# A change to a kernel

A Trainium2 kernel in raw Bass. Each change is traced through the code before it is run; then its result is given, and at the end why.

## The inputs

From the reference program:

~~~python
D_MODEL = 2048
BATCH = 1
SEQ = 256
DEPTH = 1
GRID_W = 64
CTX_LEN = 256
RWKV_HEADS = 16
RWKV_HEAD_DIM = 64
RWKV_WIDTH = RWKV_HEADS * RWKV_HEAD_DIM
DECAY_LORA = 96
ICL_LORA = 96
GATE_LORA = 64
RWKV_GN_EPS = 64e-5
GLA_HEADS = 4
GLA_KEY_DIM = 128
GLA_VAL_DIM = 256
GLA_QK_WIDTH = GLA_HEADS * GLA_KEY_DIM
GLA_V_WIDTH = GLA_HEADS * GLA_VAL_DIM
GLA_GATE_LORA = 16
GLA_TAU = 16.0
GLA_CHUNK = 64
GLA_NORM_EPS = 1e-5
D_FF_RAW = -(-8 * D_MODEL // 3)
D_FF = -(-D_FF_RAW // 256) * 256
NORM_EPS = 1e-6
RWKV_SPLITS = (RWKV_WIDTH, RWKV_WIDTH, RWKV_WIDTH, DECAY_LORA, DECAY_LORA, ICL_LORA, ICL_LORA, GATE_LORA)
GLA_SPLITS = (GLA_QK_WIDTH, GLA_QK_WIDTH, GLA_V_WIDTH, GLA_V_WIDTH, GLA_GATE_LORA, GLA_GATE_LORA)
RWKV_IN = sum(RWKV_SPLITS)
MIX_IN = RWKV_IN + sum(GLA_SPLITS)
N_IN = MIX_IN + 2 * D_MODEL
kernel_name = 'hybrid_rwkv7_gla_gated_dit_block'
~~~

The reference program's inputs, by name, type and shape:

~~~text
x: float32 [1, 256, 2048]
c: float32 [1, 2048]
ctx: float32 [1, 256, 2048]
c_ctx: float32 [2048]
ada_w: float32 [1, 2048, 12288]
ada_b: float32 [1, 12288]
norm_pre_mix: float32 [1, 2048]
norm_post_mix: float32 [1, 2048]
norm_pre_ffn: float32 [1, 2048]
norm_post_ffn: float32 [1, 2048]
w_in: float32 [1, 2048, 10720]
shift_mu: float32 [1, 3520]
rwkv_w0: float32 [1, 2, 1024]
rwkv_w2: float32 [1, 2, 96, 1024]
rwkv_a0: float32 [1, 2, 1024]
rwkv_a2: float32 [1, 2, 96, 1024]
rwkv_g2: float32 [1, 64, 1024]
rwkv_k_k: float32 [1, 1024]
rwkv_k_a: float32 [1, 1024]
rwkv_r_k: float32 [1, 16, 64]
rwkv_ln_g: float32 [1, 1024]
rwkv_ln_b: float32 [1, 1024]
w_rwkv_up: float32 [1, 1024, 2048]
gla_alpha_up: float32 [1, 2, 16, 512]
gla_alpha_b: float32 [1, 2, 512]
gla_norm_g: float32 [1, 1024]
w_gla_up: float32 [1, 1024, 2048]
w_out: float32 [1, 2048, 2048]
ffn_w_gate: float32 [1, 2048, 5632]
ffn_w_up: float32 [1, 2048, 5632]
ffn_w_down: float32 [1, 5632, 2048]
~~~

## The kernel

This version passes the check below. Parts that the changes do not touch are left out, as marked.

~~~python
import math
from contextlib import ExitStack
import concourse.bass as bass
from concourse import mybir
D = 2048
SEQ = 256
CTX = 256
GRID_W = 64
GRID_H = SEQ // GRID_W
RH, RD = 16, 64
RW = RH * RD
LORA = 96
# ... lines 13 to 17 left out
P = 128
KT = D // P
TOK = CTX + SEQ
RWKV_IN = 3 * RW + 4 * LORA + GLORA
MIX_IN = RWKV_IN + 2 * GQW + 2 * GVW + 2 * GLR
PAIRS = RW // P
C = 64
# ... lines 25 to 56 left out
KH = 8
# ... lines 58 to 63 left out
def hybrid_block(nc, A, out):
# ... lines 65 to 93 left out
    def alloc(stack, name, shape, dt=f32):
        return stack.enter_context(nc.sbuf_tensor(name, shape, dt))
# ... lines 96 to 98 left out
    with top:
# ... lines 100 to 110 left out
        class Raw:
# ... lines 112 to 118 left out
            def close(self):
# ... lines 120 to 184 left out
        def bodies(eng, n, body, peel):
            first = 1 if peel else 0
# ... lines 187 to 226 left out
def phase_inputs(nc, A, env):
    alloc, psum, sem, col = (env[k] for k in ("alloc", "psum", "sem", "col"))
# ... lines 229 to 248 left out
        q, at = COL[name], 0
# ... lines 250 to 282 left out
    with ExitStack() as st:
# ... lines 284 to 299 left out
        def low(eng, k, done_sem):
# ... lines 301 to 306 left out
        with nc.Block() as block:
# ... lines 308 to 330 left out
            def _(sp):
                for n, (to, src) in enumerate(tokens):
                    sp.dma_start(to, src).then_inc(s_xt[n], 16)
# ... lines 334 to 345 left out
            def _(pe):
                pe.wait_ge(s_const, 3)
                def turn(n):
                    pe.wait_ge(s_xt[n], 16)
                    for g in range(4):
                        b = 4 * n + g
                        if b >= 2:
                            pe.wait_ge(s_fm, b - 1)
                        for f in range(4):
                            last = pe.transpose(p_xT[b % 2][:, f * P:(f + 1) * P],
                                                tokens[n][0][:, (4 * g + f) * P:(4 * g + f + 1) * P], ident[:])
                        last.then_inc(s_xT, 1)
# ... lines 358 to 393 left out
            def _(act):
                act.wait_ge(s_const, 1)
                for tile, row, n, w, src in pieces:
                    act.dma_start(prow[row:row + n, tile, 0:w], src).then_inc(s_prow, 16)
# ... lines 398 to 494 left out
def phase_w_in(nc, A, env):
    alloc, psum, sem, Ring = (env[k] for k in ("alloc", "psum", "sem", "Ring"))
# ... lines 497 to 506 left out
    with ExitStack() as st:
        ring = Ring(st, "p", env["raw"], LATE * P // 512 * 4)
        stage = alloc(st, "stage", [P, 2, 2, TOK])
        late = LateModulation(st, env, A)
        low = alloc(st, "p_low", [P, 2, SEQ])
# ... lines 512 to 532 left out
        with nc.Block() as block:
            @block.sync
            def _(sp):
                def body(seg, i, before, prev):
                    for m in range(4):
                        src = w[:, KH * (m % 2):KH * (m % 2) + KH, bass.ds(i * 512 + (seg[0] + 256 * (m // 2)), 256)]
# ... lines 539 to 550 left out
            def _(act):
# ... lines 552 to 558 left out
                def store(seg, i, before, g, back=0):
                    act.wait_ge(s_evac, i * 2 + (2 * (before - back) + g + 1))
                    act.dma_start(px[bass.ds(i * 4 + (seg[3] + 2 * g - 4 * back), 2), :, toks(seg)]
                                  .rearrange("f p t -> p f t"), stage[:, g, :, toks(seg)]).then_inc(s_out[g], 16)
# ... lines 563 to 591 left out
            def _(dve):
                def copy(seg, i, before, g, back=0):
# ... lines 594 to 598 left out
                    if seg[2]:
                        if g or not start(i, b):
                            dve.wait_ge(s_evac, i * 2 + (2 * b + g))
                        dve.tensor_copy(low[:], both[:, :, SEQ:]).then_inc(s_low, 1)
                        dve.wait_ge(s_low, i * 2 + (2 * (wide_before(before) - back) + g + 1))
                        dve.tensor_tensor(stage[:, g, :, CTX:], both[:, :, 0:SEQ], low[:], ALU.add).then_inc(s_evac, 1)
                    else:
                        dve.tensor_copy(stage[:, g], both).then_inc(s_evac, 1)
# ... lines 607 to 631 left out
                for n, wide in enumerate(LORA_WIDE):
# ... lines 633 to 641 left out
                    dve.tensor_copy(stage[0:wide, n % 2, 0, :], pp[n % 2][0:wide, 0:TOK]).then_inc(s_evac, 1)
# ... lines 643 to 676 left out
LATE_STEPS = {0: [(1, 0, 0, cg) for cg in range(2)],
# ... lines 678 to 683 left out
class LateModulation:
    def __init__(self, st, env, A):
        assert sorted(LATE_ORDER) == [(k, cg) for k in range(KT) for cg in range(LATE_N * P // LATE_CW)]
        alloc, sem = env["alloc"], env["sem"]
# ... lines 688 to 696 left out
    def steps(self, seg, i, lo, hi, back=0):
        key = W_IN_SEGMENTS.index(seg)
        c = len(LATE_STEPS[key])
        for j in range(lo, min(hi, c)):
            per, kk, step, cg = LATE_STEPS[key][j]
# ... lines 702 to 706 left out
    def load(self, eng, seg, i, lo, hi, back=0):
# ... lines 708 to 725 left out
class Gates:
# ... lines 727 to 729 left out
        nc, alloc = env["nc"], env["alloc"]
# ... lines 731 to 735 left out
        alloc, sem = env["alloc"], env["sem"]
        self.first, self.tiles, self.banks = first, tiles, banks
        self.stage = alloc(st, f"{tag}_gate_stage", [P, self.STAGES, SEQ])
# ... lines 739 to 742 left out
    def close(self):
# ... lines 744 to 747 left out
        at = MIX_IN + P * (self.first + t)
        eng.dma_start(self.raw[:, t % 2].rearrange("p (k n) -> p k n", k=KT), self.w[:, :, at:at + P])\
           .then_inc(self.landed[t % 2], 16)
    def multiply(self, pe, at, count):
        for m in range(at, at + count):
            t, k = m // KT, m % KT
            nb = len(self.banks)
            if k == 0:
                if t >= nb:
                    pe.wait_ge(self.copied, t - nb + 1)
                pe.wait_ge(self.landed[t % 2], 16 * ((self.first + t) // 2 + 1))
# ... lines 759 to 762 left out
    def copy(self, act, t):
# ... lines 764 to 767 left out
        act.activation(self.stage[:, s], self.banks[t % len(self.banks)][:, 0:SEQ], ACT.Copy).then_inc(self.copied, 1)
# ... lines 769 to 775 left out
def phase_rwkv_pre(nc, A, out, env):
    alloc, psum, sem, col, px = (env[k] for k in ("alloc", "psum", "sem", "col", "px"))
# ... lines 778 to 802 left out
    with ExitStack() as st:
# ... lines 804 to 836 left out
        with nc.Block() as block:
# ... lines 838 to 921 left out
            def _(act):
                act.wait_ge(s_lx, 80)
                for n in range(5):
                    act.activation(lmid[:, n], lpad[:, n, :, 1:SEQ + 1], ACT.Copy,
# ... lines 926 to 931 left out
                def middle(j):
# ... lines 933 to 936 left out
                    for n, m in enumerate((PAIRS + j, 2 * PAIRS + j)):
                        act.activation(mid[:, b, n], pad[:, b, n, :, 1:SEQ + 1], ACT.Copy,
                                       scale=one_minus_mu[:, m:m + 1])
                    act.activation(rmid[:, b, :], rpad[:, b, 1:SEQ + 1], ACT.Copy, scale=one_minus_mu[:, j:j + 1])\
                       .then_inc(s_mk, 1)
                def gate(j):
# ... lines 943 to 945 left out
                    act.activation(post[:, j % 2, 1, :], pgate, ACT.Copy).then_inc(s_post, 1)
# ... lines 947 to 973 left out
            def _(pe):
# ... lines 975 to 977 left out
                for j in range(PAIRS):
                    b = j % 2
                    at = slice(j * P, (j + 1) * P)
# ... lines 981 to 1058 left out
def phase_rwkv_scan(nc, A, out, env, y_sum, yb, raw):
    alloc, psum, sem = (env[k] for k in ("alloc", "psum", "sem"))
    shared_d, r_d, dir_d, yb_d = (env[k] for k in ("shared_d", "r_d", "dir_d", "yb_d"))
    U8 = PAIRS
    GROW = 5
    names = {}
    def sm(name, d):
        if (name, d) not in names:
# ... lines 1067 to 1073 stand in the diff
        def pair_of(name, shape, dt=f32):
            return [alloc(st, f"{name}_{x}", [P] + shape, dt) for x in "fb"]
        kkv = pair_of("kkv", [2, U8, C])
        rc = pair_of("rc", [U8, C])
        ldr = pair_of("ldr", [3, U8, C])
        b = pair_of("b", [U8, C])
        e2 = pair_of("e2", [U8, C + 1])
        es = pair_of("es", [U8, C])
# ... lines 1082 to 1089 stand in the diff
        t2, r2 = [[t[:, :, n, :] for t in t2r2] for n in range(2)]
        r1 = pair_of("r1", [U8, C])
        rhs = pair_of("rhs", [U8, C])
        vt = pair_of("vt", [U8, C])
        s1t = pair_of("s1t", [U8, C])
        s2t = pair_of("s2t", [U8, C])
        u = pair_of("u", [U8, C])
        S = pair_of("S", [U8, C])
        e_end = pair_of("e_end", [U8])
        keep = alloc(st, "keep", [P, U8 * C])
        refs = alloc(st, "refs", [P, 2])
        pa = [psum(st, f"pa{d}", 2 * U8 * C) for d in range(2)]
        pb = [psum(st, f"pb{d}", 2 * U8 * C) for d in range(2)]
        BANK = 512
        gates = env["gates"].begin(st, env, "s", 2 * KT - Gates.SCAN, Gates.SCAN,
                                   [pb[1][:, n * BANK:(n + 1) * BANK] for n in range(2)])
        STRICT, INCL, LOWER, LEVEL = range(4)
        HEAD = [slice(0, C), slice(C, P)]
        def flat(t):
            return t[:].rearrange("p u c -> p (u c)")
        def quads(t):
            return t.rearrange("p (b u) c -> p b u c", b=2)
        def by_parity(t):
            return t.rearrange("p (u b) c -> p b u c", b=2)
        def over_units(t):
            return t.unsqueeze(1).unsqueeze(1).broadcast_to([P, 2, U8 // 2, C])
        def mask(n, d):
            return over_units(masks[:, d, n, :])
        def narrow(p, part=0):
            at = part * (BANK // 2)
            return p[:].rearrange("p (b x) -> p b x", b=2)[:, :, at:at + BANK // 2].rearrange("p b (u c) -> p b u c", c=C)
# ... lines 1121 to 1128 left out
        def by_token(p, j, h, part=0):
            at = h * BANK + part * (BANK // 2) + (j // 2) * C
            return p[HEAD[j % 2], at:at + C]
        def by_token_pair(p, j, h, n):
            at = h * BANK + (j // 2) * 2 * C
# ... lines 1134 to 1141 stand in the diff
            return c >= CTX // C
        def first_latent(c):
            return c == CTX // C
# ... lines 1145 to 1148 left out
        def run(step):
            def go(name, at, *which):
                if at and name in step:
                    step[name](*at, *which)
            go("prepare", HALVES[0])
            for n in range(len(HALVES) + 2):
                d = n % 2
                now = HALVES[n] if n < len(HALVES) else None
# ... lines 1157 to 1159 left out
                early = now and latent(now[0]) and last
                go("grow", lev, 0)
                go("stage", lev, 1)
                go("rhs", last)
                go("prepare1", now)
                go("grow", lev, 1)
                go("stage", lev, 2)
                go("u", last)
                go("from_state", last)
                go("prepare2", now)
                go("grow", lev, 2)
                go("stage", lev, 3)
                if early:
                    go("prepare", ahead)
                go("output", last)
                go("prepare3", now)
                go("state", last)
                go("ends", now)
                go("grow", lev, 3)
                go("stage", lev, 4)
                go("scores1", now)
# ... lines 1181 to 1187 stand in the diff
                    go("prepare", ahead)
                go("own_part", lev)
                go("inverse", lev)
        with nc.Block() as block:
            @block.sync
            def _(sp):
                for c, d in HALVES:
# ... lines 1195 to 1198 left out
                    sp.dma_start(ldr[d][:].rearrange("p a u t -> p (a u) t"), dir_d[d, :, :, at:at + C])\
# ... lines 1200 to 1202 left out
                    if c == 0 and d == 0:
                        sp.dma_start(masks[:], A["scan_masks"]).then_inc(sm("masks", 0), 16)
# ... lines 1205 to 1216 left out
            def _(dve):
                dve.memset(keep[:], 1.0).then_inc(sm("init", 0), 1)
                dve.wait_ge(sm("init", 0), 1)
                dve.memset(keep[:].rearrange("p (u c) -> p u c", u=U8)[:, :, 0:1], 0.0).then_inc(sm("init", 0), 1)
                for n, v in ((0, REF), (1, -REF)):
                    dve.memset(refs[:, n:n + 1], v).then_inc(sm("init", 0), 1)
# ... lines 1223 to 1234 stand in the diff
                    dve.wait_ge(sm("in", d), c * 16 + 16)
                    if c:
                        dve.wait_ge(sm("e_end", d), c)
                    dve.tensor_tensor_scan(out=flat(b[d])[:, rev], data0=keep[:],
                                           data1=ldr[d][:, 0].rearrange("p u c -> p (u c)")[:, rev], initial=0.0,
                                           op0=ALU.mult, op1=ALU.add).then_inc(sm("b", d), 1)
                def prepare1(c, d):
                    dve.wait_ge(sm("es", d), c + 1)
                    dve.tensor_tensor(ldr[d][:, 1:3], ldr[d][:, 1:3], es[d][:].unsqueeze(1).broadcast_to([P, 2, U8, C]),
                                      ALU.mult).then_inc(sm("s12", d), 1)
                def prepare2(c, d):
# ... lines 1246 to 1249 left out
                    dve.tensor_tensor(q12[d][:, :, 0, :], kkv[d][:, 0], decays(d, 1), ALU.mult).then_inc(sm("q1", d), 1)
                def prepare3(c, d):
                    if not latent(c):
                        return
                    dve.wait_ge(sm("rin", d), c * 16 - 48)
# ... lines 1255 to 1277 stand in the diff
                    dve.tensor_tensor(t2r2[d][:, :, 0:n, :], paired(pa[d])[:, :, 0:n, :],
                                      masks[:, d, STRICT:STRICT + n, :].unsqueeze(1).broadcast_to([P, U8, n, C]), ALU.mult)\
                       .then_inc(sm("t2", d), 1)
                    if latent(c):
                        dve.wait_ge(sm("r1s", d), c - 3)
# ... lines 1283 to 1301 stand in the diff
                                             in1=quads(half_eye[:]), op0=ALU.mult, op1=ALU.add)\
                       .then_inc(sm("inverse", d), 1)
                def state(c, d):
# ... lines 1305 to 1307 left out
                    dve.tensor_tensor(by_parity(S[d][:]), by_parity(S[d][:]), narrow(pa[d], 1), ALU.add).then_inc(sm("sadd", d), 1)
                    dve.wait_ge(sm("sadd", d), c + 1)
                    dve.wait_ge(sm("e_end", d), c + 1)
                    dve.tensor_tensor(S[d][:], S[d][:], e_end[d][:].unsqueeze(2).broadcast_to([P, U8, C]), ALU.mult)\
                       .then_inc(sm("S", d), 1)
                def output(c, d):
                    if not adds(c):
                        return
                    yat = y_sum[:, :, at_token(c, d):at_token(c, d) + C]
                    dve.wait_ge(sm("y", d), c - 3)
# ... lines 1318 to 1327 stand in the diff
                        act.wait_ge(sm("s12", d), c)
                    act.activation(es[d][:], b[d][:], ACT.Exp, bias=refs[:, 1:2], scale=-1.0).then_inc(sm("es", d), 1)
                    if c:
# ... lines 1331 to 1341 left out
                def output(c, d):
# ... lines 1343 to 1346 left out
                    act.activation(by_parity(yat), narrow(pb[d]), ACT.Copy).then_inc(sm("ycopy", d), 1)
                def tokens(c, d):
                    act.wait_ge(sm("vtr", d), c + 1)
                    act.activation(quads(vt[d][:]), narrow(pb[d]), ACT.Copy).then_inc(sm("vt", d), 1)
                def flips(c, d):
                    act.wait_ge(sm("s1tr", d), c + 1)
                    act.activation(quads(s1t[d][:]), narrow(pa[d]), ACT.Copy).then_inc(sm("s1t", d), 1)
# ... lines 1354 to 1366 stand in the diff
                def u_step(c, d):
                    act.wait_ge(sm("u", d), c + 1)
                    act.activation(quads(u[d][:]), narrow(pa[d]), ACT.Copy).then_inc(sm("uc", d), 1)
                run(dict(prepare=prepare, ends=ends, output=output,
                         tokens=tokens, flips=flips, stage=stage, close=close, rhs=rhs_copy, u=u_step))
# ... lines 1372 to 1377 left out
                pool.wait_ge(sm("gla_hi", 0), 1)
                pool.tensor_tensor(yb[:, 1], g[:], b32(yb[:, 0]), ALU.subtract).then_inc(sm("gla_lo", 0), 1)
                pool.wait_ge(sm("gla_lo", 0), 1)
# ... lines 1381 to 1387 stand in the diff
                def feat(t, j, h):
                    return t[HEAD[h], j, :]
                def tok(t, j, h):
                    return t[HEAD[j % 2], U8 // 2 * h + j // 2, :]
                def flip(t, j, h):
                    return t[HEAD[j % 2], j // 2 * 2 + h, :]
                def odd_last(t, j, h):
                    return t[HEAD[h], U8 // 2 * (j % 2) + j // 2, :]
                def held(l):
                    return tok if l % 2 else odd_last
                def scores1(c, d):
# ... lines 1399 to 1404 left out
                    if latent(c) and not first_latent(c):
                        if adds(c - 1):
                            pe.wait_ge(sm("ysum", d), 1)
# ... lines 1408 to 1416 stand in the diff
                        pe.wait_ge(sm("sadd", d), c)
                    if latent(c):
                        pe.wait_ge(sm("q2", d), c - 3)
                    for j, h in UNITS:
                        last = pe.matmul(by_token_pair(pa[d], j, h, n), feat(ldr[d][:, 2], j, h),
# ... lines 1422 to 1428 stand in the diff
                        last.then_inc(sm("r1s", d), 1)
                def turn_all(p, t, d):
                    for j in range(0, U8, 2):
                        at = (j // 4) * BANK + (j // 2 % 2) * P
                        last = pe.transpose(p[d][:, at:at + P], t[:, j:j + 2, :].rearrange("p u c -> p (u c)"), eye[:])
# ... lines 1434 to 1440 stand in the diff
                def flips(c, d):
                    pe.wait_ge(sm("t2", d), c + 1)
                    turn_all(pa, ldr[d][:, 1], d).then_inc(sm("s1tr", d), 1)
                    pe.wait_ge(sm("vt", d), c + 1)
                    turn_all(pb, ldr[d][:, 2], d).then_inc(sm("s2tr", d), 1)
                def grow(c, d, l):
                    if (c, d) == (0, 0) and l < 4:
                        gates.multiply(pe, KT + 4 * l, 4)
                    pe.wait_ge(sm("step", d), c * GROW + (l + 1))
                    if l:
# ... lines 1451 to 1466 stand in the diff
                                         start=True, stop=True)
                    last.then_inc(sm("k", d), 1)
# ... lines 1469 to 1474 stand in the diff
                def rhs_sum(c, d):
                    if c:
                        pe.wait_ge(sm("S", d), c)
                    pe.wait_ge(sm("own", d), c + 1)
                    for j, h in UNITS:
                        last = pe.matmul(by_token(pb[d], j, h), feat(q12[d][:, :, 0, :], j, h), feat(S[d], j, h), start=False, stop=True, skip_group_check=True)
                    last.then_inc(sm("rhs", d), 1)
                def u_step(c, d):
                    pe.wait_ge(sm("inverse", d), c + 1)
                    pe.wait_ge(sm("rhsc", d), c + 1)
                    for j, h in UNITS:
                        last = pe.matmul(by_token(pa[d], j, h), tok(xt[d], j, h), tok(rhs[d], j, h), start=True, stop=True)
                    last.then_inc(sm("u", d), 1)
                def from_state(c, d):
# ... lines 1489 to 1491 left out
                    for j, h in UNITS:
                        last = pe.matmul(by_feature(pb[d], j, h), feat(S[d], j, h), feat(q12[d][:, :, 1, :], j, h), start=j < 2, stop=False, skip_group_check=True)
                    last.then_inc(sm("from_state", d), 1)
                def output(c, d):
# ... lines 1496 to 1500 left out
                    for j, h in UNITS:
                        pe.matmul(by_feature(pb[d], j, h), flip(vt[d], j, h), tok(r2[d], j, h), start=False, stop=False, skip_group_check=True)
                    pe.wait_ge(sm("uc", d), c + 1)
                    for j, h in UNITS:
                        last = pe.matmul(by_feature(pb[d], j, h), tok(u[d], j, h), tok(r1[d], j, h), start=False, stop=True, skip_group_check=True)
                    last.then_inc(sm("y", d), 1)
                def state(c, d):
# ... lines 1508 to 1512 left out
                    for four in FOURS:
                        for j, h in four:
                            pe.matmul(by_feature(pa[d], j, h, 1), flip(s2t[d], j, h), flip(vt[d], j, h), start=True, stop=False)
                        for j, h in four:
                            last = pe.matmul(by_feature(pa[d], j, h, 1), flip(s1t[d], j, h), tok(u[d], j, h), start=False, stop=True)
                    last.then_inc(sm("st", d), 1)
                run(dict(scores1=scores1, scores2=scores2, tokens=tokens, flips=flips,
                         grow=grow, inverse=inverse, own_part=own_part, rhs=rhs_sum, u=u_step,
                         from_state=from_state, state=state, output=output))
GLA_COPY = {4: 6, 8: 8, 13: 10}
def phase_gla(nc, A, out, env):
    alloc, psum, sem, col, px = (env[k] for k in ("alloc", "psum", "sem", "col", "px"))
    ident, ones, yb_d = (env[k] for k in ("ident", "ones", "yb_d"))
    BT = SEQ // P
# ... lines 1527 to 1544 left out
    with ExitStack() as st:
# ... lines 1546 to 1562 left out
        S = [alloc(st, f"g_S{d}", [P, GH, GV]) for d in range(2)]
# ... lines 1564 to 1577 left out
        with nc.Block() as block:
# ... lines 1579 to 1619 left out
            def _(act):
# ... lines 1621 to 1641 left out
                for f in range(GH):
                    act.activation(q[:, f].rearrange("p (c r) -> p c r", r=GRID_H),
                                   qr[:, f].rearrange("p (r c) -> p c r", c=GRID_W), ACT.Copy, scale=float(GK) ** -0.5)
                    act.activation(q_twice[:, f].rearrange("p (c r) -> p c r", r=GRID_H),
                                   qr[:, f].rearrange("p (r c) -> p c r", c=GRID_W), ACT.Copy,
                                   scale=2 * float(GK) ** -0.5).then_inc(s_qp, 1)
                for n in range(2 * VT * BT // 4):
                    act.wait_ge(s_vt, n + 1)
                    blk, f = n // 2, 4 * (n % 2)
                    act.activation(vt[:, blk, f * P:(f + 4) * P], pl[n % 4][:], ACT.Copy).then_inc(s_vtc, 1)
                for d in range(2):
# ... lines 1653 to 1655 left out
                    for n in range(2):
                        act.wait_ge(s_kt, 2 * d + n + 1)
                        act.activation(kct[:, 2 * n:2 * n + 2].rearrange("p f b s -> p (f b s)"), pl[n][:], ACT.Copy)\
                           .then_inc(s_ktc, 1)
                    for n in range(2):
                        act.wait_ge(s_S, 2 * d + n + 1)
                        act.activation(S[d][:, 2 * n:2 * n + 2, :].rearrange("p f v -> p (f v)"), pl[2 + n][:], ACT.Copy)\
# ... lines 1663 to 1665 left out
                for n, (l, d) in enumerate(ORDER):
# ... lines 1667 to 1671 left out
                    if l == LEVELS - 1:
                        act.wait_ge(s_att, n + 1)
                        src, dst = (0, 1) if d == 0 else (1, 0)
                        act.activation(att[:, :, src, dst, :], pl[2 * (n % 2)][:].rearrange("p (h t) -> p h t", h=GH),
                                       ACT.Copy).then_inc(s_sel2, 1)
# ... lines 1677 to 1691 left out
            def _(dve):
                step = [0]
                def done(ins):
                    step[0] += 1
                    ins.then_inc(s_v2, 1)
                    dve.wait_ge(s_v2, step[0])
# ... lines 1698 to 1786 left out
            def _(pe):
# ... lines 1788 to 1802 left out
                for n in range(2 * VT * BT // 4):
# ... lines 1804 to 1811 left out
                    for f in range(4):
                        src = vr[:, f0 + f, blk * P:(blk + 1) * P] if blk < BT else vp[:, f0 + f, (blk - BT) * P:(blk - BT + 1) * P]
# ... lines 1814 to 1838 left out
                def level(n, kk, qq, cross):
                    if n >= 2:
                        pe.wait_ge(s_sel, 2 * min(n - 1, 2 * (LEVELS - 1)))
                    if n >= 2 * (LEVELS - 1) + 2:
                        pe.wait_ge(s_sel2, 1)
                    blocks = ([(0, 1), (1, 0)][cross[1]],) if cross else ((0, 0), (1, 1))
                    for i, (sb, tb) in enumerate(blocks):
                        for h in range(GH):
                            last = pe.matmul(pl[2 * (n % 2) + i][:, h * P:(h + 1) * P], kk[:, h, sb * P:(sb + 1) * P],
                                             qq[:, h, tb * P:(tb + 1) * P], start=True, stop=True)
                    last.then_inc(s_att, 1)
# ... lines 1850 to 1891 left out
def phase_mix(nc, A, out, env, y, ya, yb, m, h2, hid, slots, raw, place):
# ... lines 1893 to 1923 left out
    low = place("m_low", 120, [P, 2, SEQ])
# ... lines 1925 to 1933 left out
    stage = place("f_stage", 130, [P, 2, SEQ])
# ... lines 1935 to 1953 left out
    with ExitStack() as st:
# ... lines 1955 to 1970 left out
        with nc.Block() as block:
# ... lines 1972 to 2020 left out
            def _(act):
                def low_half(t):
# ... lines 2023 to 2025 left out
                    act.activation(low[:], two_banks(pp[t % 2], 1), ACT.Copy).then_inc(s_low, 1)
# ... lines 2027 to 2034 left out
                def ya_hi(c):
                    act.wait_ge(s_y, c + 1)
                    act.activation(two(ya[:, 0], c), two(y, c), ACT.Copy).then_inc(s_yahi, 1)
                def m_hi(n):
                    act.wait_ge(s_m, n + 1)
                    act.activation(m[:, 0, 2 * n:2 * n + 2, :], work[:, n % 2], ACT.Copy).then_inc(s_hi, 1)
# ... lines 2041 to 2103 left out
                for p in range(KT // 2):
                    act.wait_ge(s_hb, 2 * p + 2)
                    act.activation(h2[:, 0, 2 * p:2 * p + 2, :], hb[:, p % 2], ACT.Copy).then_inc(s_hhi, 1)
                def gate_sigmoid(n):
# ... lines 2108 to 2110 left out
                    act.activation(sig[:], stage[:], ACT.Sigmoid).then_inc(s_fsig, 1)
                def hid_hi(n, at):
                    act.wait_ge(s_fb, n + 1)
                    act.activation(hid[:, 0, bass.ds(at, 2), :], stage[:], ACT.Copy).then_inc(s_fhi, 1)
                def body(i):
                    for g in range(2):
                        first = isinstance(i, int) and i == 0 and g == 0
# ... lines 2118 to 2153 left out
            def _(dve):
# ... lines 2155 to 2160 left out
                def gate_b(t):
                    at = slice(2 * t, 2 * t + 2)
                    dve.wait_ge(s_low, t + 1)
                    dve.tensor_tensor(gated[:, at, :], two_banks(pp[t % 2], 0), low[:], ALU.add).then_inc(s_sum, 1)
# ... lines 2165 to 2167 left out
                def gate_a(n):
                    t = NT + n
                    dve.wait_ge(s_low, t + 1)
                    dve.tensor_tensor(work[:, n % 2], two_banks(pp[t % 2], 0), low[:], ALU.add).then_inc(s_sum, 1)
# ... lines 2172 to 2277 left out
                def sums(n, g):
# ... lines 2279 to 2285 left out
                    dve.tensor_tensor(stage[:], two_banks(pf[g][0], 0), half[:, 0], ALU.add).then_inc(s_gate, 1)
                    dve.wait_ge(s_flow, n * 2 + 2)
                    dve.tensor_tensor(up[:], two_banks(pf[g][1], 0), half[:, 1], ALU.add).then_inc(s_up, 1)
                def finish(n):
                    dve.wait_ge(s_fsig, n + 1)
                    dve.tensor_tensor(stage[:], stage[:], sig[:], ALU.mult).then_inc(s_a, 1)
                    dve.wait_ge(s_a, n + 1)
                    dve.wait_ge(s_up, n + 1)
                    dve.tensor_tensor(stage[:], stage[:], up[:], ALU.mult).then_inc(s_fb, 1)
                def hid_lo(n, at):
                    dve.wait_ge(s_fhi, n + 1)
                    dve.tensor_tensor(hid[:, 1, bass.ds(at, 2), :], stage[:], b32(hid[:, 0, bass.ds(at, 2), :]),
                                      ALU.subtract).then_inc(s_flo, 1)
                def body(i):
                    for g in range(2):
                        first = isinstance(i, int) and i == 0 and g == 0
                        for n in range(4 * g, 4 * g + 4):
                            if not (first and n < 2):
                                fring.split_lo(dve, n, tile_no(i, 8, n))
                            if n % 4 == 0 and not first:
                                sums(i * 2 + (g - 1), 1 - g)
                            if n % 4 == 1 and not first:
                                finish(i * 2 + (g - 1))
                            if n % 4 == 3 and not first:
# ... lines 2310 to 2337 left out
            def _(pe):
                def up_half(t, v):
# ... lines 2340 to 2343 left out
                    for f in range(2):
                        for k in range(KH):
                            at = slice(k * 256 + f * P, k * 256 + (f + 1) * P)
# ... lines 2347 to 2370 left out
                def product(k, b, c, part, low, first=False, stop=False):
                    w = ring.lo if low else ring.hi
                    return pe.matmul(po[4 * b + c][:], m[:, part, k, b * P:(b + 1) * P],
                                     w[:, k % RAW, 512 * c:512 * c + 512], start=first, stop=stop)
                for k in range(KT - RAW):
# ... lines 2376 to 2378 left out
                    for b in range(2):
                        for c in range(4):
                            if k == 0 and b == 1 and c % 2 == 0:
                                pe.wait_ge(s_sum, 2 * NT - 1 + c // 2)
                            product(k, b, c, 0, False, first=k == 0)
# ... lines 2384 to 2398 left out
                def turn(p, b):
                    if p >= 4:
                        pe.wait_ge(s_hb, 2 * p - 6)
                    for f in range(2):
                        k = 2 * p + f
                        at = f * SEQ + b * P
                        last = pe.matmul(pT[p % 4][:, at:at + P], x[:, b, k * P:(k + 1) * P], diag[:, b, :],
                                         start=True, stop=True)
                    if b:
                        last.then_inc(s_T, 1)
                def ffn(g, b, n, f, k):
                    at = slice((k % KH) * 256 + f * P, (k % KH) * 256 + (f + 1) * P)
                    return mm_wide(pe, pf[g][b][:, 512 * f:512 * f + 512], fring.hi[:, n % fring.S, at],
                                   fring.lo[:, n % fring.S, at], h2, k, k == 0, k == KT - 1)
                for b in range(2):
                    pe.wait_ge(s_diag, b + 1)
                    for p in range(3):
                        turn(p, b)
                for p in range(KT // 2):
# ... lines 2418 to 2426 left out
                    if p + 3 < KT // 2:
                        turn(p + 3, 0)
                        turn(p + 3, 1)
# ... lines 2430 to 2445 left out
                def down(t, b, c, part, low, first=False, stop=False):
                    v = dring.lo if low else dring.hi
                    return pe.matmul(pd[4 * b + c][:], hid[:, part, t, b * P:(b + 1) * P],
                                     v[:, t % 2, 512 * c:512 * c + 512], start=first, stop=stop)
                for t in range(ND - 2):
# ... lines 2451 to 2453 left out
                    for b in range(2):
                        if t == 0:
                            pe.wait_ge(s_up, 2 * NU - 1 + b)
                        for c in range(4):
                            down(t, b, c, 0, False, first=t == 0)
# ... lines 2459 to 2473 left out
def phase_tail(nc, A, out, env):
    alloc, end_phase = env["alloc"], env["end_phase"]
    tail_at, gates = env["tail_at"], env["gates"]
    base = tail_at + 64 * 1024
    with ExitStack() as st_room:
# ... lines 2479 to 2487 left out
        gates.close()
# ... lines 2489 to 2491 left out
        hid = place("hid", 0, [P, 2, FF // P, SEQ], f32r)
        phase_mix(nc, A, out, env, y, ya, yb, m, h2, hid, slots, raw, place)
        raw.close()
# ... lines 2495 to 2501 stand in the diff
    for d in range(2):
# ... lines 2503 to 2510 stand in the diff
    s, t = np.arange(P)[:, None], np.arange(P)[None, :]
    m = np.zeros((P, 2, 7, P), np.float32)
    for d in range(2):
# ... lines 2514 to 2516 left out
def head_rows():
    import numpy as np
    p, n, h = np.arange(P)[:, None, None], np.arange(PAIRS)[None, :, None], np.arange(2 * PAIRS)[None, None, :]
    pick = (h == 2 * n + p // RD).astype(np.float32)
    return {"head_pick": pick, "head_spread": np.ascontiguousarray(pick.transpose(2, 1, 0))}
# ... lines 2522 to 2527 left out
def kernel(**inputs):
    import numpy as np
# ... lines 2530 to 2533 left out
    for name in _INS:
        a = np.ascontiguousarray(inputs[name])
# ... lines 2536 to 2544 left out
~~~

## The check

Each version is built for the chip and then run in the instruction-level simulator with its race detector on. The run must end, and the outputs must be finite and agree with the reference within bounds. A version can fail by a data race, a semaphore race, a deadlock, NaN or inf, wrong values, a read of memory that it has not written, or a refusal by the build. The simulator fills memory that was never written with NaN and refuses most reads of bytes that still belong to an earlier tile.

## Change 1, to the kernel above

~~~diff
--- before.py
+++ after.py
@@ -1067,7 +1067,7 @@
             names[name, d] = sem(f"s_{name}_{'fb'[d]}")
         return names[name, d]
     with ExitStack() as st:
-        masks = alloc(st, "masks", [P, 2, 3 + GROW, C])
+        masks = alloc(st, "masks", [P, 2, 4 + GROW, C])
         half_eye = alloc(st, "half_eye", [P, U8, C])
         g = alloc(st, "b_gla", [P, U8, SEQ])
         eye = env["ident"]
@@ -1082,8 +1082,8 @@
         q12 = pair_of("q12", [U8, 2, C])
         first = pair_of("first", [U8, C])
         grown = pair_of("grown", [U8, C])
-        turned = pair_of("turned", [U8, C])
-        step = pair_of("step", [U8, C])
+        opening = pair_of("opening", [U8, C])
+        steps = [pair_of(f"step{n}", [U8, C]) for n in range(2)]
         cross = pair_of("cross", [U8, C])
         xt = pair_of("xt", [U8, C])
         t2r2 = pair_of("t2r2", [U8, 2, C])
@@ -1134,8 +1134,10 @@
             return p[HEAD[j % 2], at:at + n * C]
         def placed(l):
             return by_token if l % 2 else by_feature
-        def level(d, l):
-            return (pb if l % 2 else pa)[d]
+        def step_of(d, l):
+            return steps[l % 2][d] if l else opening[d]
+        def joined(d):
+            return slice(0, C // 2) if d else slice(C // 2, C)
         LAST = NCH - 1
         HALVES = [(c, d) for c in range(NCH) for d in range(2)]
         def latent(c):
@@ -1181,7 +1183,6 @@
                 go("scores2", now)
                 go("grow", lev, 4)
                 go("close", lev)
-                go("open", now)
                 go("tokens", now)
                 go("flips", now)
                 if not early:
@@ -1223,12 +1224,12 @@
                 for h in range(2):
                     own = eye[HEAD[h], HEAD[h]]
                     dve.tensor_scalar(half_eye[HEAD[h]], own.unsqueeze(1).broadcast_to([C, U8, C]), 0.5, None, ALU.mult).then_inc(sm("init", 0), 1)
-                    for t in cross + first:
+                    for t in cross + first + opening:
                         dve.tensor_copy(t[HEAD[h]], own.unsqueeze(1).broadcast_to([C, U8, C])).then_inc(sm("init", 0), 1)
                 for d in range(2):
                     edge = C if d else 0
                     dve.memset(e2[d][:, :, edge:edge + 1], math.exp(REF)).then_inc(sm("init", 0), 1)
-                dve.wait_ge(sm("init", 0), 16)
+                dve.wait_ge(sm("init", 0), 20)
                 dve.wait_ge(sm("cleared", 0), 2)
                 def prepare(c, d):
                     rev = slice(None, None, -1 if d else 1)
@@ -1255,23 +1256,19 @@
                     if not first_latent(c):
                         dve.wait_ge(sm("y", d), c - 4)
                     dve.tensor_tensor(q12[d][:, :, 1, :], rc[d][:], decays(d, 0), ALU.mult).then_inc(sm("q2", d), 1)
-                def turn(c, d, l, src):
-                    dve.transpose(turned[d][:], src).then_inc(sm("turned", d), 1)
-                    dve.wait_ge(sm("turned", d), c * GROW + (l + 1))
-                    dve.tensor_tensor(quads(step[d][:]), quads(turned[d][:]), mask(LEVEL + l, d), ALU.mult)\
+                def stage(c, d, l):
+                    dve.wait_ge(sm("back", d), c * GROW + l)
+                    dve.tensor_tensor(quads(step_of(d, l)[:]), narrow(pb[d]), mask(LEVEL + l, d), ALU.mult)\
                        .then_inc(sm("step", d), 1)
-                def stage(c, d, l):
-                    dve.wait_ge(sm("step", d), c * GROW + l)
-                    dve.wait_ge(sm("level", d), c * GROW + l)
-                    turn(c, d, l, narrow(level(d, l - 1)))
                 def scores1(c, d):
                     if c:
                         dve.wait_ge(sm("level", d), c * GROW)
                     else:
                         dve.wait_ge(sm("masks", 0), 16)
-                    dve.wait_ge(sm("n", d), c + 1)
-                    dve.copy_predicated(quads(first[d][:]), mask(LOWER, d).bitcast(mybir.dt.uint32), narrow(pb[d]))\
-                       .then_inc(sm("first", d), 1)
+                    dve.wait_ge(sm("nt", d), c + 1)
+                    dve.copy_predicated(quads(first[d][:]), mask(LOWER, d).bitcast(mybir.dt.uint32), narrow(pb[d]))
+                    dve.copy_predicated(quads(opening[d][:]), mask(LEVEL, d).bitcast(mybir.dt.uint32), narrow(pb[d], 1))\
+                       .then_inc(sm("step", d), 1)
                 def scores2(c, d):
                     n = 2 if latent(c) else 1
                     dve.wait_ge(sm("t2r2", d), c + 1)
@@ -1283,19 +1280,12 @@
                         dve.tensor_tensor(quads(r1[d][:]), narrow(pb[d]), mask(INCL, d), ALU.mult)\
                            .then_inc(sm("r1", d), 1)
                 def close(c, d):
-                    low, high = (32, 0) if d else (0, 32)
-                    dve.wait_ge(sm("grown", d), c * GROW + GROW)
+                    at = joined(d)
+                    dve.wait_ge(sm("back", d), c * GROW + GROW)
                     if c:
                         dve.wait_ge(sm("k", d), c)
-                    for h in range(2):
-                        dve.transpose(cross[d][64 * h + low:64 * h + low + 32, :, high:high + 32],
-                                      grown[d][64 * h + high:64 * h + high + 32, :, low:low + 32])\
-                           .then_inc(sm("cross", d), 1)
-                def open_(c, d):
-                    dve.wait_ge(sm("first", d), c + 1)
-                    if c:
-                        dve.wait_ge(sm("step", d), c * GROW)
-                    turn(c, d, 0, first[d][:])
+                    dve.tensor_tensor(quads(cross[d][:])[:, :, :, at], narrow(pb[d])[:, :, :, at],
+                                      mask(LEVEL + GROW, d)[:, :, :, at], ALU.mult).then_inc(sm("cross", d), 1)
                 def inverse(c, d):
                     dve.wait_ge(sm("k", d), c + 1)
                     dve.scalar_tensor_tensor(out=quads(xt[d][:]), in0=narrow(pa[d]), scalar=0.5,
@@ -1318,10 +1308,10 @@
                     dve.wait_ge(sm("ycopy", 1 - d), 2)
                     dve.tensor_tensor(by_parity(yat), by_parity(yat), narrow(pb[d]), ALU.add).then_inc(sm("ysum", d), 1)
                 run(dict(prepare=prepare, prepare1=prepare1, prepare2=prepare2, prepare3=prepare3, stage=stage, scores1=scores1, scores2=scores2,
-                         close=close, open=open_, inverse=inverse, state=state, output=output))
+                         close=close, inverse=inverse, state=state, output=output))
             @block.scalar
             def _(act):
-                act.wait_ge(sm("init", 0), 16)
+                act.wait_ge(sm("init", 0), 20)
                 def prepare(c, d):
                     act.wait_ge(sm("b", d), c + 1)
                     if c:
@@ -1354,13 +1344,13 @@
                     act.wait_ge(sm("s2tr", d), c + 1)
                     act.activation(quads(s2t[d][:]), narrow(pb[d]), ACT.Copy).then_inc(sm("s2t", d), 1)
                 def stage(c, d, l):
-                    act.wait_ge(sm("turned", d), c * GROW + (l + 1))
-                    act.activation(quads(grown[d][:]), narrow(level(d, l - 1)), ACT.Copy).then_inc(sm("grown", d), 1)
+                    act.wait_ge(sm("level", d), c * GROW + l)
+                    act.activation(quads(grown[d][:]), narrow(pa[d]), ACT.Copy).then_inc(sm("grown", d), 1)
                     if (c, d, l) == (0, 0, 4):
                         gates.copy(act, 1)
                 def close(c, d):
                     act.wait_ge(sm("level", d), c * GROW + GROW)
-                    act.activation(quads(grown[d][:]), narrow(level(d, GROW - 1)), ACT.Copy).then_inc(sm("grown", d), 1)
+                    act.activation(quads(grown[d][:]), narrow(pa[d]), ACT.Copy).then_inc(sm("grown", d), 1)
                 def rhs_copy(c, d):
                     act.wait_ge(sm("rhs", d), c + 1)
                     act.activation(quads(rhs[d][:]), narrow(pb[d]), ACT.Copy).then_inc(sm("rhsc", d), 1)
@@ -1381,7 +1371,7 @@
             @block.tensor
             def _(pe):
                 gates.multiply(pe, 0, KT)
-                pe.wait_ge(sm("init", 0), 16)
+                pe.wait_ge(sm("init", 0), 20)
                 pe.wait_ge(sm("cleared", 0), 2)
                 FOURS = [[(j, 0), (j + 1, 1), (j, 1), (j + 1, 0)] for j in range(0, U8, 2)]
                 UNITS = [unit for four in FOURS for unit in four]
@@ -1408,9 +1398,12 @@
                         else:
                             pe.wait_ge(sm("ycopy", d), c - 4)
                     for j, h in UNITS:
-                        last = pe.matmul(by_token(pb[d], j, h), feat(q12[d][:, :, 0, :], j, h), feat(ldr[d][:, 1], j, h),
+                        pe.matmul(by_token(pb[d], j, h), feat(q12[d][:, :, 0, :], j, h), feat(ldr[d][:, 1], j, h),
+                                  start=True, stop=True)
+                    for j, h in UNITS:
+                        last = pe.matmul(by_token(pb[d], j, h, 1), feat(ldr[d][:, 1], j, h), feat(q12[d][:, :, 0, :], j, h),
                                          start=True, stop=True)
-                    last.then_inc(sm("n", d), 1)
+                    last.then_inc(sm("nt", d), 1)
                 def scores2(c, d):
                     n = 2 if latent(c) else 1
                     if c:
@@ -1422,7 +1415,7 @@
                                          q12[d][HEAD[h], j, 0:n, :].rearrange("p q c -> p (q c)"), start=True, stop=True)
                     last.then_inc(sm("t2r2", d), 1)
                     if latent(c):
-                        pe.wait_ge(sm("first", d), c + 1)
+                        pe.wait_ge(sm("step", d), c * GROW + 1)
                         for j, h in UNITS:
                             last = pe.matmul(by_token(pb[d], j, h), feat(ldr[d][:, 1], j, h), feat(q12[d][:, :, 1, :], j, h),
                                              start=True, stop=True)
@@ -1434,7 +1427,7 @@
                     return last
                 def tokens(c, d):
                     pe.wait_ge(sm("in_kkv", d), c * 16 + 16)
-                    pe.wait_ge(sm("first", d), c + 1)
+                    pe.wait_ge(sm("step", d), c * GROW + 1)
                     if latent(c):
                         pe.wait_ge(sm("r1", d), c - 3)
                     turn_all(pb, kkv[d][:, 1], d).then_inc(sm("vtr", d), 1)
@@ -1451,16 +1444,20 @@
                         pe.wait_ge(sm("grown", d), c * GROW + l)
                     if l == 0:
                         pe.wait_ge(sm("s1t", d), c + 1)
-                    if l == 1:
                         pe.wait_ge(sm("s2t", d), c + 1)
                     src, of = (grown, held(l - 1)) if l else (first, tok)
+                    at = joined(d) if l == GROW - 1 else slice(0, C)
                     for j, h in UNITS:
-                        last = pe.matmul(placed(l)(level(d, l), j, h), of(step[d], j, h), of(src[d], j, h),
+                        last = pe.matmul(placed(l)(pb[d], j, h)[:, at], of(src[d], j, h), of(step_of(d, l), j, h)[:, at],
+                                         start=True, stop=True)
+                    last.then_inc(sm("back", d), 1)
+                    for j, h in UNITS:
+                        last = pe.matmul(placed(l)(pa[d], j, h), of(step_of(d, l), j, h), of(src[d], j, h),
                                          start=True, stop=True)
                     last.then_inc(sm("level", d), 1)
                 def inverse(c, d):
                     pe.wait_ge(sm("grown", d), c * GROW + GROW)
-                    pe.wait_ge(sm("cross", d), c * 2 + 2)
+                    pe.wait_ge(sm("cross", d), c + 1)
                     of = held(GROW - 1)
                     for j, h in UNITS:
                         last = pe.matmul(placed(GROW)(pa[d], j, h), of(grown[d], j, h), of(cross[d], j, h),
@@ -1469,6 +1466,7 @@
                 def own_part(c, d):
                     pe.wait_ge(sm("t2", d), c + 1)
                     pe.wait_ge(sm("vt", d), c + 1)
+                    pe.wait_ge(sm("cross", d), c + 1)
                     for j, h in UNITS:
                         last = pe.matmul(by_token(pb[d], j, h), tok(t2[d], j, h), flip(vt[d], j, h), start=j < 2, stop=False, skip_group_check=True)
                     last.then_inc(sm("own", d), 1)
@@ -2495,7 +2493,7 @@
 def scan_masks():
     import numpy as np
     i, t = np.arange(P)[:, None] % C, np.arange(C)[None, :]
-    m = np.zeros((P, 2, 8, C), np.float32)
+    m = np.zeros((P, 2, 9, C), np.float32)
     def joins(src, dst, l, back):
         src_half, dst_half = (1, 0) if back else (0, 1)
         return (src >> l + 1 == dst >> l + 1) & (src >> l & 1 == src_half) & (dst >> l & 1 == dst_half)
@@ -2503,8 +2501,8 @@
         m[:, d, 0] = i > t if d else i < t
         m[:, d, 1] = i >= t if d else i <= t
         m[:, d, 2] = i < t if d else i > t
-        for l in range(5):
-            m[:, d, 3 + l] = joins(i, t, l, d) | (i == t)
+        for l in range(6):
+            m[:, d, 3 + l] = joins(i, t, l, d) | (i == t) & (l > 0)
     return {"scan_masks": m}
 def gla_masks():
     import numpy as np
~~~

### Trace

1. The hunks, in order.
 - `masks` grows from 8 to 9 planes.
 - `turned` and `step` go. `opening` and `steps` (two pairs) come.
 - `level(d,l)` goes. `step_of` and `joined` come.
 - `go("open", now)` is removed.
 - `opening` joins the identity fill, and `init` waits move from 16 to 20 on three engines.
 - DVE `stage` reads `pb[d]` after `back`. `scores1` does two `copy_predicated` and increments `step`.
 - `close` writes `cross` by a masked multiply, with one increment.
 - ACT `stage`/`close` always read `pa[d]`, after `level`.
 - PE `scores1` adds a second product in part 1 of `pb[d]`, semaphore `nt`. `scores2` and `tokens` wait on `step`.
 - `grow` issues a `back` product into `pb[d]` and a `level` product into `pa[d]`; the `s2t` wait moves to l = 0.
 - `inverse` waits `cross` c+1, and `own_part` also waits `cross`.
 - `scan_masks` builds six level masks, level 0 without its diagonal.

2. Is 20 the right init count? `keep` gives 2 and `refs` gives 2. Each h gives 1 for `half_eye` plus 6 for the list `cross + first + opening`, so 14 for two. `e2` gives 2. The total is 2+2+14+2 = 20. The old count was 4+10+2 = 16, which agrees with its constant. DVE, ACT and PE all wait for 20.

3. Mask shape: `3 + GROW` was 8 and `4 + GROW` is 9; numpy builds `(P, 2, 9, C)`. The plane indices are LEVEL+l = 3..8 for l = 0..5. The declaration of the DRAM input is left out. In `joins(i, t, l, d) | (i == t) & (l > 0)`, `&` binds first, so the diagonal drops only at l = 0.

4. Does `opening` hold the old first step? PE part 0 gives N[a,b] = q1[a]·s1[b]. Part 1 swaps the operands and gives N[b,a]. Forward, `joins` at l = 0 picks a even, b = a+1, where N[b,a] lies in the LOWER region that `first` keeps. The diagonal is the identity written at init and never predicated. The old form was transpose(first) times joins-or-diagonal, the same matrix. For d = 1 both halves flip, with the same result. Other cells stay zero from init, and every chunk rewrites the same cells.
 Addresses: `by_token(..., 1)` writes at h*512+256+(j//2)*64. `narrow(pb[d], 1)` reads columns 256..511 of each bank. They match, and every read column is written by the 16 units.

5. Level products. `level` = stepᵀ·src, and `back` = srcᵀ·step, its exact transpose. Both use `placed(l)`, so `steps` and `grown` get the same unit layout. The next trip reads both with `held(l-1)`. At l = 0 both operands use `tok`, which is the `by_token` layout of scores1. Lhs and rhs always share a partition half. Names: l = 0 reads `opening`; l = 1 and 3 read `steps[1]`; l = 2 and 4 read `steps[0]`. Each of the `steps` is written by `stage(l)` before its first read.

6. Semaphore values for c = 0: scores1 makes `step` 1. grow 0 waits step ≥ 1, then gives back 1 and level 1. DVE stage 1 waits back ≥ 1 and makes step 2. ACT stage 1 waits level ≥ 1 and makes grown 1. grow 1 waits step ≥ 2 and grown ≥ 1. grow 4 waits step 5 and grown 4, and gives back 5, level 5. `close` on DVE waits back 5, on ACT level 5, making grown 5. For c = 1 scores1 makes step 6, and grow 0 waits 5+1. For c = 7 the same offset is 35; scores1 gives 36 and stage 4 gives 40. One engine increments each semaphore, so no wait can be met by another's increment.

7. Overwrites. Can grow l overwrite `pb[d]` while DVE still reads it? The `step` wait of l+1 follows that read. Can it overwrite `pa[d]` under ACT? `grown` ≥ c*5+l follows that copy. Can `stage(l)` overwrite `steps[l%2]` while grow l-2's level product reads it? `back` l comes from grow l-1, later on PE, and the Trainium skill's page "TensorE: Matmul & The Clock Gate" states that matmuls start and complete in program order. The same argument covers `grown`: its wait on level c*5+l follows both products of grow l-1, and at l = 1 also `inverse(c-1)`. `opening` and `first` are rewritten only after `level` c*5, hence after the grow 0 that read them.

8. Does grow 0 clear live data in `pb[d]`? `flips` left `s2tr` there, and the `s2t` wait now stands at l = 0 along with `s1t`. `vt` was waited before `s2tr` was issued, and `r1` before `tokens`. Closed.

9. The first `copy_predicated` in `scores1` has no increment; PE reads `first` after `step`. The second instruction is later on the same DVE queue, which the skill's "PSUM — Partial Sum Buffer" gives as strict FIFO, and its increment follows completion. The kernel already relies on this form on ACT (`mid` then `rmid` with `s_mk`). The two write different tiles, so neither depends on the other. Their PSUM source is in one bank, read by one engine, and PE next writes `pb[d]` only after `step` c*5+1 (`scores2` and `tokens`).

10. Last level. `at` is 32:64 forward and 0:32 backward. Only those columns of `pb[d]` are written by grow 4, and `close` reads only those. Mask 8 forward keeps rows 0–31 against columns 32–63, the block the old DVE transpose copied. Rows 32–63 keep only the diagonal, which a product of unit triangular matrices makes 1. The other columns of `cross` stay identity. For c > 0 `close` waits `k` ≥ c, after the inverse product that read `cross`.

11. Does `own_part` destroy `pb[d]` before `close` has read it? The new `cross` ≥ c+1 wait orders that. Its `start=j < 2` clears each bank and half once, as the four units (0,0),(1,1),(0,1),(1,0) hit distinct bank/half pairs. The next PE writes to that direction's `pb` are `rhs_sum`; the grows between belong to the other direction. The accumulated group survives. The single-shot `start=True` products of scores1 part 1 and part 0 share a bank but accumulate nothing.

12. Gates use columns 0:256 of both banks of `pb[1]`. During grow of (0,0) the `back` and `level` products touch only `pb[0]` and `pa[0]`. `gates.copy(act, 1)` stays at stage 4, after the gate products issued in grows 0–3. PE `scores1(0,1)` comes after; its guarding lines are left out and were needed already for the part 0 write in the same banks.

13. Deadlock. PE order in a trip is grow 3, scores1, scores2, grow 4, tokens, flips, own_part, inverse. DVE does stage 4 (needs grow 3), scores1, scores2, close (needs grow 4), inverse. Within the trip `own_part` needs only that `close`, whose `k` is a chunk old. No cycle. Removed semaphores `n`, `first` and `turned` have no remaining printed waiter.

14. Operands. VectorE reads one PSUM input in each new instruction, with fp32 SBUF outputs. All start at partition 0, so no cross-quadrant pair appears. The `back` product at l = 4 has 32 columns, inside a bank. SBUF grows by one pair (4 KiB) and 512 bytes per partition. The total cannot be formed because allocations are left out.

15. Weighing: no fault is found. The riskiest new access is the `back` product of grow sharing `pb[d]` with s2t, close and own_part. It is closed by `pe.wait_ge(sm("s2t", d), c + 1)` at l = 0, the `step` wait, and `cross` in `own_part`. What is left is the unseen SBUF total and unseen waits. The forecast is a pass.

Verdict before the run: it passes the check (chance of passing: 85 in 100).

### Result

The version passed the check. It also gave the right result on a Trainium2 chip.

## Why change 1 passed

A near version failed with a data race:

~~~text
PsumBankConflict: PSUM bank conflict (core 0): PE WRITE(pb0) and the earlier DVE READ(pb0) both use PSUM bank 4, partitions 0-31, and nothing orders them: the earlier instruction is DVE instruction #501 and engine PE is only synchronized with DVE instructions through #500.
Prior Instruction I-6158 : DVE CopyPredicated out=[dt.float32@opening_f_set:[[512, 128], [1, 512]]] in=[dt.uint32@masks_set+192:[[1152, 128], [0, 2], [0, 4], [1, 64]], dt.float32@pb0_set+256:[[1024, 128], [512, 2], [1, 256]]]  update:S[s_step_f]++1
[cut]
~~~

From that version to this one:

~~~diff
--- before.py
+++ after.py
@@ -1267,6 +1267,5 @@
                         dve.wait_ge(sm("masks", 0), 16)
                     dve.wait_ge(sm("nt", d), c + 1)
-                    dve.copy_predicated(quads(first[d][:]), mask(LOWER, d).bitcast(mybir.dt.uint32), narrow(pb[d]))\
-                       .then_inc(sm("first", d), 1)
+                    dve.copy_predicated(quads(first[d][:]), mask(LOWER, d).bitcast(mybir.dt.uint32), narrow(pb[d]))
                     dve.copy_predicated(quads(opening[d][:]), mask(LEVEL, d).bitcast(mybir.dt.uint32), narrow(pb[d], 1))\
                        .then_inc(sm("step", d), 1)
@@ -1417,5 +1416,5 @@
                     last.then_inc(sm("t2r2", d), 1)
                     if latent(c):
-                        pe.wait_ge(sm("first", d), c + 1)
+                        pe.wait_ge(sm("step", d), c * GROW + 1)
                         for j, h in UNITS:
                             last = pe.matmul(by_token(pb[d], j, h), feat(ldr[d][:, 1], j, h), feat(q12[d][:, :, 1, :], j, h),
@@ -1429,5 +1428,5 @@
                 def tokens(c, d):
                     pe.wait_ge(sm("in_kkv", d), c * 16 + 16)
-                    pe.wait_ge(sm("first", d), c + 1)
+                    pe.wait_ge(sm("step", d), c * GROW + 1)
                     if latent(c):
                         pe.wait_ge(sm("r1", d), c - 3)
@@ -2504,5 +2503,5 @@
         m[:, d, 2] = i < t if d else i > t
         for l in range(6):
-            m[:, d, 3 + l] = joins(i, t, l, d) | (i == t)
+            m[:, d, 3 + l] = joins(i, t, l, d) | (i == t) & (l > 0)
     return {"scan_masks": m}
 def gla_masks():
~~~

The change puts two PSUM products side by side in `pb[d]`, and DVE `scores1` reads them with two `copy_predicated`. PE writes the same banks again in `tokens`, and in `scores2` for latent chunks. The weak place is which of the two reads releases those writes.

In the near version the first copy incremented `first`. The second, into `opening`, incremented `step`. Both PE sites waited `pe.wait_ge(sm("first", d), c + 1)`, which covers only the first read. The message shows this: the unordered read is the `CopyPredicated` into `opening_f_set` from `pb0_set+256`, instruction #501, while PE is synchronized only through #500. The PE write is likely `tokens`; the message does not name it. `turn_all` writes columns 0 to 255 of each bank and the read takes 256 to 511. The bytes differ but the bank is shared, and the skill page on PSUM asks for guarding by bank and quadrant.

Here both sites wait `pe.wait_ge(sm("step", d), c * GROW + 1)`. The second copy makes that increment, and the first copy is ahead of it on VectorE's strict FIFO queue, so one wait covers both reads.

The near version's level 0 mask also kept the diagonal, which would put products over the identity of `opening`. That fault alone was not run.

The trace in hindsight. The forecast was right. Step 9 decided it: PE writes `pb[d]` again only after `step` c*5+1.

Step 9 is false in "Their PSUM source is in one bank": `pb[d]` holds 2*8*64 = 1024 fp32, two banks, and each copy reads 256 columns of both.

Step 14 is false in "VectorE reads one PSUM input in each new instruction" and "All start at partition 0": the new `opening` identity copies read `eye` in SBUF, and those for h = 1 start at partition 64, input and output alike.

Step 12 rested on left-out guards before `scores1`, step 14 on an SBUF total that cannot be formed, and step 3 on the unseen input declaration. The pass settles all three for this build, and the chip run gave the right result.

To carry over. When a second read of a PSUM bank is added behind an existing one, check that every later PE write to that bank and quadrant is ordered after the last read, even where the columns differ.
